# A change to a kernel

A Trainium2 kernel in Tile. Each change is traced through the code before it is run; then its result is given, and at the end why.

## The inputs

From the reference program:

~~~python
D_MODEL = 1024
BATCH = 1
SEQ = 256
DEPTH = 1
N_META = 16
BLOCK = 128
LEAD_PAD = BLOCK - N_META
SB_HEAD_DIM = 64
SB_WIDTH = D_MODEL // 2
SB_HEADS = SB_WIDTH // SB_HEAD_DIM
HG_HEAD_DIM = 128
HG_WIDTH = D_MODEL - SB_WIDTH
HG_HEADS = HG_WIDTH // HG_HEAD_DIM
MIX_WIDTH = SB_WIDTH + HG_WIDTH
IN_SPLITS = [SB_WIDTH, SB_WIDTH, SB_WIDTH, HG_WIDTH, HG_WIDTH, HG_WIDTH, HG_WIDTH]
IN_PROJ_WIDTH = sum(IN_SPLITS)
N_GROUPS = 4
EXPERTS_PER_GROUP = 8
N_EXPERTS = N_GROUPS * EXPERTS_PER_GROUP
TOP_K_IN_GROUP = 2
EXPERT_FF = D_MODEL // 2
MOE_BLOCK = 128
EPS = 1e-6
DEPTH_2 = 2
N_MEM = 256
HEAD_DIM = 64
MAIN_W = 3 * D_MODEL // 4
N_HEADS = MAIN_W // HEAD_DIM
MEM_HEADS = 4
MEM_W = D_MODEL - MAIN_W
MEM_HEAD_DIM = MEM_W // MEM_HEADS
MIX_W = MAIN_W + MEM_W
NSA_KV_HEADS = 1
NSA_KV_W = NSA_KV_HEADS * HEAD_DIM
CMP_LEN = 32
CMP_STRIDE = 16
CMP_HIDDEN = 4 * HEAD_DIM
SLC_BLOCK = 64
SLC_TOPK = 16
WINDOW = 512
NSA_Q_CHUNK = 64
FORCE_SCORE = 1.0e4
MOBA_BLOCK = 256
def setup_inputs(seed=0):
    out = dict(first_inputs(seed))
    for name, value in second_inputs(seed + 1).items():
        if name != "x":
            out[name + "_2"] = value
    return out
def setup_inputs(seed=0):
    import zlib
    import numpy as np
    out = dict(_drawn_inputs(seed))
    spreads = {}
    factors = {'hg_gain': 3.282,
     'g_ffn': 2.777,
     'b_router_group': 7.214,
     'b_router_expert': 6.059,
     'g_final': 2.701,
     'a_cmp_pe_k_2': 8.0,
     'a_cmp_w1_k_2': 3.085,
     'a_cmp_w2_k_2': 3.262,
     'a_cmp_pe_v_2': 6.098,
     'a_w_mem_kv_2': 2.828,
     'b_w_mem_kv_2': 2.88,
     'ffn_conv_b_2': 8.0}
    for name, (base, spread) in spreads.items():
        noise = np.random.default_rng([zlib.crc32(name.encode()), seed]).standard_normal(out[name].shape)
        drawn = base * np.exp(spread * noise) if base else spread * noise
        out[name] = jnp.asarray(drawn.astype(out[name].dtype))
    for name, factor in factors.items():
        out[name] = (out[name] * factor).astype(out[name].dtype)
    return out
~~~

## The kernel

This version passes the check below. Parts that the changes do not touch are left out, as marked.

~~~python
from contextlib import ExitStack
import numpy as np
import concourse.bass as bass
import concourse.tile as tile
from concourse import mybir
F32 = mybir.dt.float32
F32R = mybir.dt.float32r
I32 = mybir.dt.int32
U32 = mybir.dt.uint32
AF = mybir.ActivationFunctionType
ALU = mybir.AluOpType
AX = mybir.AxisListType
# ... lines 13 to 19 stand in the diff
def shape_consts():
    p = np.arange(128)[:, None] % 64
# ... lines 22 to 30 left out
    K = Ctx()
    nc = K.nc = tc.nc
    K.tc, K.I, K.out, K.tap = tc, I, out, tap
    def mm(o, a, b, start, stop):
        return nc.tensor.matmul(o, a, b, start=start, stop=stop, skip_group_check=True)
    def bank():
        return K.psp.tile([128, 512], F32, name="ps", tag="ps")
    def wtile():
        return K.ring.tile([128, 4096], F32, name="wt", tag="wt")
    def rpow(dst, src, scale, eps, on=nc.gpsimd):
        n = dst.shape[-1]
        on.tensor_scalar(out=dst, in0=src, scalar1=scale, scalar2=eps, op0=ALU.mult, op1=ALU.add)
        return nc.gpsimd.tensor_tensor(out=dst, in0=dst, in1=K.mhalf[:, 0:n], op=ALU.pow).ins
    def split(src, dims, dst=None, on=nc.vector):
        wh, wl = dst or (K.wsp.tile([128, 1024], F32R, name=n, tag=n) for n in ("wh", "wl"))
        n = 1
        for d in dims:
            n *= d
        wh, wl = [t[:, 0:n].rearrange("p (a b) -> p a b", a=dims[0]) for t in (wh, wl)]
        with ExitStack() as es:
            if K.nbehind:
                K.nbehind -= 1
                for i in K.behind:
                    es.enter_context(tc.issue_after(i))
            nc.scalar.copy(wh, src)
            on.tensor_tensor(out=wl, in0=src, in1=wh.bitcast(F32), op=ALU.subtract)
        return wh, wl
    def pulse(n, ps=None):
        ps = ps or bank()
        for _ in range(n):
            mm(ps[:, 384:512], K.ident, K.ident, True, True)
    K.nbehind = 0
    K.pulse = pulse
    K.mm, K.bank, K.wtile, K.rpow, K.split = mm, bank, wtile, rpow, split
    return K
def mixer(K):
    nc, tc, I, tap, mm, bank, rpow, split = K.nc, K.tc, K.I, K.tap, K.mm, K.bank, K.rpow, K.split
    ident, epsr, h = K.ident, K.epsr, K.h
    V = nc.vector
# ... lines 70 to 72 left out
    a1 = p2.enter_context(tc.tile_pool(name="a1", bufs=1))
    early = ExitStack()
    e1 = early.enter_context(tc.tile_pool(name="e1", bufs=1))
    meta = e1.tile([16, D], F32, name="meta")
    xin = I["x"][0].rearrange("(t p) d -> p t d", p=128)
    nc.sync.dma_start(h[:, 0], xin[:, 0])
    nc.scalar.dma_start(meta, I["meta_tokens"])
    nc.scalar.dma_start(h[:, 1], xin[:, 1])
    nc.scalar.preload_act_table_set("sigmoid_and_others")
# ... lines 82 to 90 stand in the diff
    quarters = [w_in[:, :, 512 * s + 128 * c:512 * s + 128 * c + 128] if s not in (2, 5) else
                w_in[:, 2 * c:2 * c + 2, 512 * s:512 * s + 512] for s in (4, 3, 6, 0, 1, 2, 5) for c in range(4)]
    quarters += [w_out[:, k:k + 1] for k in W_OUT]
    qtile = K.wtile()
    views, loads = [], []
    def refill():
        n = len(views)
        if n < len(quarters):
            q = quarters[n]
# ... lines 100 to 117 stand in the diff
                            fill=0.0, base=0, channel_multiplier=1)
    negone = a1.tile([128, 128], F32, name="negone")
    V.memset(negone, -1.0)
    bd64 = a1.tile([128, 128], F32, name="bd64")
# ... lines 122 to 128 left out
    metri = a1.tile([128, 128], F32, name="metri")
    V.memset(metri, 0.0)
    am = a1.tile([128, 8, 32], F32, name="am")
    V.memset(am, 0.0)
# ... lines 133 to 144 stand in the diff
    def parts():
        pend.append(next(stream))
        return pend.pop(0)
    an = e1.tile([128, 2, D], F32, name="an")
    mq = e1.tile([16, D], F32, name="mq")
    ssq, rstd = ([a1.tile([128, 1], F32, name=f"{n}{t}") for t in range(3)] for n in ("ssq", "rstd"))
    V.memset(ssq[2], 1.0)
    gmix = a1.tile([128, 8], F32, name="gmix")
    par = a1.tile([128, 24], F32, name="par")
    sbg = par[:, 8:12]
# ... lines 155 to 190 stand in the diff
                                       in1=ah[:, k].bitcast(F32), op0=ALU.mult, op1=ALU.subtract)
    begun = ExitStack()
    for i in (a, b):
        begun.enter_context(tc.issue_after(i.ins))
    with tc.issue_after(K.late):
        for j in range(4):
            nc.gpsimd.affine_select(out=metri[32 * j:32 * j + 32, 32 * j:32 * j + 32],
                                    in_=negone[32 * j:32 * j + 32, 0:32], pattern=[[-1, 32]],
                                    compare_op=ALU.is_ge, fill=0.0, base=0, channel_multiplier=1)
            nc.gpsimd.affine_select(out=metri[32 * j:32 * j + 32, 32 * j:32 * j + 32],
                                    in_=metri[32 * j:32 * j + 32, 32 * j:32 * j + 32], pattern=[[0, 32]],
# ... lines 202 to 231 stand in the diff
            po = bank()
            for k in range(8):
                mm(po[:, 0:n], wh[:, k], ah[:, k, c0:], k == 0, False)
# ... lines 235 to 240 stand in the diff
        V.memset(dstm, 0.0)
        po = [bank() for _ in range(2)]
        pm = bank()
        for kp in range(4):
            (wh, wl), wt = parts()
            for kk in range(2):
                k = 2 * kp + kk
                for t in range(2):
                    ts = slice(16 + 128 * t, 144 + 128 * t)
# ... lines 250 to 269 left out
    def evac_f(c, po):
        s1 = a3.tile([128, 272], F32, name="s1", tag="kq", bufs=2)
        nc.scalar.activation(lf[:, c], po, AF.Sigmoid)
        nc.scalar.activation(s1, po, AF.Sigmoid, scale=-1.0)
        V.tensor_scalar(out=hkm[:, c], in0=s1[:, 0:16], scalar1=omlb[:, c:c + 1], scalar2=None, op0=ALU.mult)
        V.tensor_scalar(out=hk[:, c], in0=s1[:, 16:272], scalar1=omlb[:, c:c + 1], scalar2=None, op0=ALU.mult)
    last = []
    def evac_silu(dst):
        def f(c, po):
# ... lines 279 to 290 stand in the diff
    behind.enter_context(tc.issue_after(getattr(tab, "ins", tab)))
    hv = a4.tile([128, 2, 512], F32, name="hv", tag="hv")
    hvm = a4.tile([128, 4, 128], F32, name="hvm")
    kmA = a3.tile([128, 4, 32], F32, name="kmA")
    kmB = a3.tile([128, 4, 32], F32, name="kmB")
# ... lines 296 to 299 left out
    def hg_scan():
        for c in range(4):
            nc.scalar.activation(lf[:, c], lf[:, c], AF.Ln, scale=omlb[:, c:c + 1], bias=lb[:, c:c + 1])
            for (dst, o, n) in ((bcm[:, c], 0, 16), (bc[:, c, 0:128], 16, 128), (bc[:, c, 128:256], 144, 128)):
                V.tensor_tensor_scan(out=dst, data0=ones[:, 0:n], data1=lf[:, c, o:o + n], initial=0.0,
                                     op0=ALU.mult, op1=ALU.add)
    def hg_inter():
# ... lines 307 to 313 stand in the diff
        nc.scalar.activation(dec.unsqueeze(2), bc[:, :, 127:128], AF.Exp)
        V.tensor_tensor(out=kmB[:, :, 0:16], in0=kmA[:, :, 0:16], in1=dec.unsqueeze(2).to_broadcast([128, 4, 16]),
                        op=ALU.mult)
        qi = st["qi"] = a3.tile([128, 4, 256], F32, name="qi", tag="kq", bufs=2)
        nc.scalar.activation(qi, bc, AF.Exp)
        V.tensor_tensor(out=qi, in0=qi, in1=hq, op=ALU.mult)
        kx = st["kx"] = a2.tile([128, 4, 128], F32, name="kx", tag="spe")
        V.tensor_tensor(out=kx, in0=bc[:, :, 127:128].to_broadcast([128, 4, 128]), in1=bc[:, :, 0:128], op=ALU.subtract)
        nc.scalar.activation(kx, kx, AF.Exp)
        V.tensor_tensor(out=kx, in0=kx, in1=hk[:, :, 0:128], op=ALU.mult)
# ... lines 324 to 400 left out
        V.scalar_tensor_tensor(out=s[:, 0:n], in0=z, scalar=0.0, in1=e, op0=ALU.max, op1=ALU.add)
# ... lines 402 to 404 left out
        nc.gpsimd.affine_select(out=v, in_=v, pattern=[[0, 2], [1, 128]], compare_op=ALU.is_gt,
                                fill=0.0, base=0, channel_multiplier=-1)
# ... lines 407 to 452 left out
                w = a2.tile([128, 512], F32, name="wA", tag="wA")
# ... lines 454 to 456 left out
                w = a2.tile([128, 512], F32, name="wB", tag="wB")
# ... lines 458 to 463 left out
    def sb_pv(qd):
        def f():
            wA, wB = st["w", qd]
            qs = US[qd]
            ob = bank()
            for i in range(2):
# ... lines 470 to 474 left out
                for u in range(2):
                    hd = 2 * c + u
                    mm(o_[u][:, 128:256], sv[:, 1, 64 * hd:64 * hd + 64], wB[u][:, 128 * i:128 * i + 128], False, False)
                for u in range(2):
                    mm(o_[u], svm[qs, c, 64 * u:64 * u + 64], wB[u][qs, ci], False, True)
# ... lines 480 to 492 stand in the diff
             [lev_mm(5), sb_z(1), lambda: sb_pv(0)()()], [lev_prep(6)],
             [lev_mm(6), lev_mm(7), hg_done, sb_corr(1)], [sb_exp(1), hg_scores]]
    proj_T(16, lambda c, po: nc.scalar.mul(qT[:, c], po, 0.125))
# ... lines 496 to 501 left out
    rest = [hg_pv(0), hg_pv(1)]
    rest.pop(0)()
    rest.append(sb_pv(1)())
# ... lines 505 to 535 stand in the diff
    K.wsp1.close()
def norm_mix(nc, bank, mm, pool, ob, avg, epsr, gains, gate, mixh, mixl, c0):
    sq = pool.tile([128, 512], F32, name="sq", tag="spe")
    nc.scalar.activation(sq, ob, AF.Square)
    def rest():
        ms = bank()
        mm(ms, avg, sq, True, True)
        rs = pool.tile([128, 512], F32, name="rs", tag="sps", bufs=4)
        nc.scalar.activation(rs, ms, AF.Ln, bias=epsr)
        nc.scalar.activation(rs, rs, AF.Exp, scale=-0.5)
        for i in range(2):
            s = slice(256 * i, 256 * i + 256)
            nc.vector.scalar_tensor_tensor(out=rs[:, s], in0=ob[:, s], scalar=gains[i], in1=rs[:, s], op0=ALU.mult, op1=ALU.mult)
        r3 = rs.rearrange("p (a b) -> p a b", a=2)
        if gate is not None:
            nc.vector.tensor_tensor(out=r3, in0=r3, in1=gate, op=ALU.mult)
        nc.scalar.copy(mixh[:, c0:c0 + 2], r3)
        nc.vector.tensor_tensor(out=mixl[:, c0:c0 + 2], in0=r3, in1=mixh[:, c0:c0 + 2].bitcast(F32), op=ALU.subtract)
# ... lines 554 to 556 left out
BOOST = 5
def expert_stream(K):
    nc, I = K.nc, K.I
    wg_d, wu_d, wd_d = (I[n][0] for n in ("w_expert_gate", "w_expert_up", "w_expert_down"))
# ... lines 561 to 563 left out
    for g in range(8):
        for kk in range(4):
# ... lines 566 to 570 left out
        if g in (1, 3):
            w = I["a_w_mem_kv_2" if g == 1 else "b_w_mem_kv_2"]
            seq.append(w[0].rearrange("(k p) f -> p k f", p=128))
    tiles = []
    def fetch(n):
        while len(tiles) < min(n, len(seq)):
# ... lines 577 to 583 stand in the diff
                t = K.spare.tile([128, 4096], F32, name="st", tag="st")
            else:
                t = K.wtile()
            v = t[:, 0:s.shape[1] * s.shape[2]].rearrange("p (a b) -> p a b", a=s.shape[1])
            if i < len(seq) - 1:
                nc.sync.dma_start(v, s)
            else:
                for hs in (slice(0, 512), slice(512, 1024)):
                    K.last_load = nc.sync.dma_start(v[:, :, hs], s[:, :, hs])
            tiles.append(v)
    pos = [0]
    def take():
        fetch(pos[0] + 1)
# ... lines 597 to 602 stand in the diff
    wg_d, wu_d, wd_d = (I[n][0] for n in ("w_expert_gate", "w_expert_up", "w_expert_down"))
    es = ExitStack()
    K.sp = K.ctx.enter_context(tc.tile_pool(name="sp", bufs=1))
# ... lines 606 to 652 stand in the diff
    def sm(name, n, dt=F32, pool=None):
        return (pool or mpre).tile([128, 2, n], dt, name=name)
    gl, el = lg[:, :, 0:4], lg[:, :, 4:36]
    gmax = sm("gmax", 1)
    V.tensor_reduce(out=gmax, in_=gl, axis=AX.X, op=ALU.max)
    ge = sm("ge", 4)
    V.tensor_tensor(out=ge, in0=gl, in1=gmax.to_broadcast([128, 2, 4]), op=ALU.subtract)
    nc.scalar.activation(ge, ge, AF.Exp)
    pg = sm("pg", 1)
    V.tensor_reduce(out=pg, in_=ge, axis=AX.X, op=ALU.add)
    V.reciprocal(pg, pg)
    gi = sm("gi", 4)
    V.tensor_tensor(out=gi, in0=gl, in1=gmax.to_broadcast([128, 2, 4]), op=ALU.is_lt)
    V.scalar_tensor_tensor(out=gi, in0=gi, scalar=100.0, in1=iota[:, 0:4].unsqueeze(1).to_broadcast([128, 2, 4]),
                           op0=ALU.mult, op1=ALU.add)
    gsel = sm("gsel", 1)
    V.tensor_reduce(out=gsel, in_=gi, axis=AX.X, op=ALU.min)
    goh = sm("goh", 4)
    V.tensor_tensor(out=goh, in0=iota[:, 0:4].unsqueeze(1).to_broadcast([128, 2, 4]), in1=gsel.to_broadcast([128, 2, 4]),
                    op=ALU.not_equal)
    em = sm("em", 32)
    for t in range(2):
        V.scalar_tensor_tensor(out=em[:, t].rearrange("p (g e) -> p g e", g=4),
                               in0=goh[:, t].unsqueeze(2).to_broadcast([128, 4, 8]), scalar=-1e30,
                               in1=el[:, t].rearrange("p (g e) -> p g e", g=4), op0=ALU.mult, op1=ALU.add)
# ... lines 678 to 680 left out
        V.max(out=v8[:, t], in_=em[:, t])
        V.max_index(out=i8[:, t], in_max=v8[:, t], in_values=em[:, t])
# ... lines 683 to 686 left out
    V.tensor_tensor(out=e2, in0=v8[:, :, 1:2], in1=v8[:, :, 0:1], op=ALU.subtract)
    nc.scalar.activation(e2, e2, AF.Exp)
    V.tensor_scalar(out=gt[:, :, 0:1], in0=e2, scalar1=1.0, scalar2=None, op0=ALU.add)
    V.reciprocal(gt[:, :, 0:1], gt[:, :, 0:1])
    V.tensor_tensor(out=gt[:, :, 0:1], in0=gt[:, :, 0:1], in1=pg, op=ALU.mult)
    V.tensor_tensor(out=gt[:, :, 1:2], in0=gt[:, :, 0:1], in1=e2, op=ALU.mult)
    oh = sm("oh", 64, pool=mp)
    oh4 = oh.rearrange("p t (j e) -> p t j e", j=2)
    for t in range(2):
        V.tensor_tensor(out=oh4[:, t], in0=iota[:, 0:32].unsqueeze(1).to_broadcast([128, 2, 32]),
                        in1=idx[:, t].unsqueeze(2).to_broadcast([128, 2, 32]), op=ALU.is_equal)
    ohs = sm("ohs", 32)
    V.tensor_tensor(out=ohs, in0=oh4[:, :, 0], in1=oh4[:, :, 1], op=ALU.add)
# ... lines 700 to 709 left out
        V.tensor_tensor(out=rk[:, t].rearrange("p (j e) -> p j e", j=2), in0=oh4[:, t],
                        in1=pr[:, 32 * t:32 * t + 32].unsqueeze(1).to_broadcast([128, 2, 32]), op=ALU.mult)
    rank = sm("rank", 2)
    V.tensor_reduce(out=rank, in_=rk.rearrange("p t (j e) -> p t j e", j=2), axis=AX.X, op=ALU.add)
    nofit = sm("nofit", 2, pool=mp)
    V.tensor_scalar(out=nofit, in0=rank, scalar1=float(CAP), scalar2=4096.0, op0=ALU.is_ge, op1=ALU.mult)
    slot = mp.tile([128, 2, 2], F32, name="slot")
    V.scalar_tensor_tensor(out=slot, in0=idx, scalar=float(CAP), in1=rank, op0=ALU.mult, op1=ALU.add)
    slotted = V.tensor_tensor(out=slot, in0=slot, in1=nofit, op=ALU.add)
    gate = mp.tile([128, 2, 2], F32, name="gate")
    V.tensor_copy(gate, gt)
    tap("slot", slot)
    tap("gate", gate)
# ... lines 723 to 762 stand in the diff
                        for hf in range(2):
                            hs_ = h[:, t, 512 * hf:512 * hf + 512]
                            V.scalar_tensor_tensor(out=hs_, in0=py[t][hf], scalar=gcol, in1=hs_, op0=ALU.mult, op1=ALU.add)
    def gather(b):
        s = slot
        if b:
            s = m2.tile([128, 2, 2], F32, name="sb", tag="sb")
            V.tensor_scalar(out=s, in0=slot, scalar1=-256.0 * b, scalar2=None, op0=ALU.add)
        ohb = m2.tile([128, 2, 256], F32R, name="ohb", tag="ohb")
        gw = m2.tile([128, 2, 256], F32, name="gw", tag="gw")
        tmp = m2.tile([128, 2, 256], F32, name="tmp", tag="tmp")
        for t in range(2):
            V.tensor_scalar(out=tmp[:, t], in0=iota, scalar1=s[:, t, 0:1], scalar2=None, op0=ALU.is_equal)
            picked = V.scalar_tensor_tensor(out=ohb[:, t], in0=iota, scalar=s[:, t, 1:2], in1=tmp[:, t],
# ... lines 777 to 784 stand in the diff
            V.scalar_tensor_tensor(out=gw[:, t], in0=tmp[:, t], scalar=gate[:, t, 0:1], in1=gw[:, t],
# ... lines 786 to 804 left out
        ps = bank()
# ... lines 806 to 813 left out
    V.tensor_reduce(out=cmax, in_=pc[:, 0:32], axis=AX.X, op=ALU.max)
    over = mp.tile([128, 1], I32, name="over")
    V.tensor_scalar(out=over, in0=cmax, scalar1=float(CAP), scalar2=None, op0=ALU.is_gt)
    gov = mp.tile([128, 2, 32], F32, name="gov")
    V.scalar_tensor_tensor(out=nofit, in0=nofit, scalar=1.0 / 4096, in1=gt, op0=ALU.mult, op1=ALU.mult)
    for t in range(2):
        V.tensor_tensor(out=rk[:, t].rearrange("p (j e) -> p j e", j=2), in0=oh4[:, t],
                        in1=nofit[:, t].unsqueeze(2).to_broadcast([128, 2, 32]), op=ALU.mult)
    V.tensor_tensor(out=gov, in0=rk[:, :, 0:32], in1=rk[:, :, 32:64], op=ALU.add)
    cur = None
    for g in range(8):
# ... lines 825 to 829 left out
        for kk in range(4):
            for j in range(2):
                w = take()
                for c in range(2):
                    k = 2 * kk + c
# ... lines 835 to 840 stand in the diff
        if g2 == 1 and g < 7:
            nxt = gather(g // 2 + 1)
        hs = K.m2b.tile([128, 512], F32, name="hs", tag="hs")
        nc.scalar.activation(hs, pgu[0], AF.Silu)
        V.tensor_tensor(out=hs, in0=hs, in1=pgu[1], op=ALU.mult)
# ... lines 846 to 848 left out
        hT = K.m2b.tile([128, 4, 128], F32, name="hT", tag="hT")
# ... lines 850 to 869 left out
        for hf in range(2):
            nc.scalar.copy(ye[:, hf], pd[hf])
        for t in range(2):
            for hf in range(2):
# ... lines 874 to 882 stand in the diff
    def tail(first):
# ... lines 884 to 887 left out
        junk = m2.tile([128, 8, 256], F32, name="fjunk", tag="xe")
# ... lines 889 to 897 left out
        def factor(t):
            f = fr[:, t:t + 1]
            V.scalar_tensor_tensor(out=f, in0=ss[:, t, 1:2], scalar=1.0 / D, in1=ss[:, t, 0:1], op0=ALU.mult, op1=ALU.add)
            K.late = nc.gpsimd.tensor_tensor(out=f, in0=f, in1=K.mhalf[:, 0:1], op=ALU.pow).ins
            V.tensor_scalar(out=dg[:, t, 0:128], in0=ident, scalar1=f, scalar2=None, op0=ALU.mult)
# ... lines 903 to 967 left out
        K.behind = [a.ins, b.ins]
# ... lines 969 to 974 left out
NH = 12
DFF = 2816
NF = 22
LEAD = 5
# ... lines 979 to 986 left out
    oh = np.zeros((33, 384), np.float32)
# ... lines 988 to 997 left out
def early_loads(K, gffT):
    nc, I, rs = K.nc, K.I, K.rs
    K.wr = rs.tile([128, 8, 36], F32, name="wr")
    nc.gpsimd.dma_start(K.wr[:, :, 0:4], I["w_router_group"][0].rearrange("(k p) e -> p k e", p=128))
    nc.gpsimd.dma_start(K.wr[:, :, 4:36], I["w_router_expert"][0].rearrange("(k p) e -> p k e", p=128))
    for k in range(8):
        nc.gpsimd.tensor_scalar(out=K.wr[:, k], in0=K.wr[:, k], scalar1=gffT[:, k:k + 1], scalar2=None, op0=ALU.mult)
    K.br = rs.tile([128, 36], F32, name="br")
    nc.gpsimd.dma_start(K.br[:, 0:4], I["b_router_group"].to_broadcast([128, 4]))
    nc.gpsimd.dma_start(K.br[:, 4:36], I["b_router_expert"].to_broadcast([128, 32]))
    K.gfx = K.con.tile([128, 8], F32, name="gfx")
    nc.gpsimd.dma_start(K.gfx.rearrange("p (k c) -> p k c", c=2), I["g_ffn"][0].rearrange("(k p c) -> p k c", p=128, c=2))
    K.gfT = K.con.tile([128, 8], F32, name="gfT")
    nc.vector.tensor_copy(K.gfT, gffT)
    K.pe = rs.tile([32, 128], F32, name="pe")
    nc.gpsimd.dma_start(K.pe[0:16], I["a_cmp_pe_k_2"][0].rearrange("(j l) d -> j (l d)", l=2))
    nc.gpsimd.dma_start(K.pe[16:32], I["a_cmp_pe_v_2"][0].rearrange("(j l) d -> j (l d)", l=2))
    K.cn = rs.tile([128, 2, 128], F32, name="cn")
    for i in range(2):
        nc.gpsimd.dma_start(K.cn[0:66, i], I["ffn_conv_w_2"][i].rearrange("w (c p) -> (w c) p", p=128))
        nc.gpsimd.dma_start(K.cn[66:88, i], I["ffn_conv_b_2"][i:i + 1].rearrange("o (c p) -> (o c) p", p=128))
# ... lines 1019 to 1025 stand in the diff
    rl = a1.tile([33, NH], F32R, name="rl")
    nc.vector.tensor_copy(rh, rb)
    nc.vector.tensor_tensor(out=rl, in0=rb, in1=rh.bitcast(F32), op=ALU.subtract)
# ... lines 1029 to 1035 stand in the diff
    nc, bank, ident, con = K.nc, K.bank, K.ident, K.con
    K.swap = con.tile([128, 128], F32, name="swap")
    with K.tc.issue_after(K.late):
        nc.gpsimd.tensor_copy(K.swap[:, 0:64], ident[:, 64:128])
# ... lines 1040 to 1104 left out
def second(K, tail):
# ... lines 1106 to 1137 left out
    K.lnp = es.enter_context(tc.tile_pool(name="lnp", bufs=1, side="right"))
    s2 = es.enter_context(tc.tile_pool(name="s2", bufs=2))
# ... lines 1140 to 1227 left out
    def final_norm(po, gb, bb):
        ov = K.out.rearrange("(t p) d -> p t d", p=128)
        for t in range(2):
            st = s2.tile([128, 2, 6], F32, name="bst", tag="bst")
            for hf in range(2):
                s = h[:, t, HF[hf]]
                V.scalar_tensor_tensor(out=s, in0=s, scalar=ALPHA, in1=po[t][hf], op0=ALU.mult, op1=ALU.add)
                V.bn_stats(out=st[:, hf], in_=s)
            mv = s2.tile([128, 2], F32, name="bmv", tag="bmv")
# ... lines 1237 to 1246 stand in the diff
        for hf in range(2):
            for ah, al, wh, wl in parts:
                mm(po[t][hf], ah[:, ts], wh[:, hf], first, False)
                mm(po[t][hf], al[:, ts], wh[:, hf], False, False)
                mm(po[t][hf], ah[:, ts], wl[:, hf], False, last and ah is parts[-1][0])
    tiles = {}
    def chunk(i, f):
# ... lines 1254 to 1259 left out
        wa, wb, wo = tiles[i, q]
# ... lines 1261 to 1268 left out
    def layer(i, before):
        ls = ExitStack()
        at = ls.enter_context(tc.tile_pool(name="at", bufs=1))
# ... lines 1272 to 1668 left out
    def ffn(i, before):
        fs = ExitStack()
        s3 = fs.enter_context(tc.tile_pool(name="s3", bufs=2))
# ... lines 1672 to 1741 left out
def build(tc, I, out, tap=None):
# ... lines 1743 to 1745 left out
    with ctx:
        con = K.con = ctx.enter_context(tc.tile_pool(name="con", bufs=1))
# ... lines 1748 to 1752 left out
        K.ident = con.tile([128, 128], F32, name="ident")
        nc.gpsimd.memset(K.ident, 1.0)
        nc.gpsimd.affine_select(out=K.ident, in_=K.ident, pattern=[[1, 128]], compare_op=ALU.is_equal,
                                fill=0.0, base=0, channel_multiplier=-1)
        K.epsr = con.tile([128, 1], F32, name="epsr")
        nc.vector.memset(K.epsr, EPS)
        K.mhalf = con.tile([128, 4], F32, name="mhalf")
# ... lines 1760 to 1766 stand in the diff
        second(K, moe(K))
_INS = [
    'x', 'meta_tokens', 'lb_logits', 'g_mix', 'w_in', 'sb_gain', 'hg_gain', 'w_out', 'g_ffn', 'w_router_group',
# ... lines 1770 to 1790 left out
~~~

## The check

Each version is built for the chip and then run in the instruction-level simulator with its race detector on. The run must end, and the outputs must be finite and agree with the reference within bounds. A version can fail by a data race, a semaphore race, a deadlock, NaN or inf, wrong values, a read of memory that it has not written, or a refusal by the build. The simulator fills memory that was never written with NaN and refuses most reads of bytes that still belong to an earlier tile. Tile gives a tile its slot at its first write; tiles of one tag take their slots in the order in which the code first writes them, while other ready work may be reordered; a deadlock over slots is found when the kernel is built.

## Change 1, to the kernel above

~~~diff
--- before.py
+++ after.py
@@ -13,7 +13,8 @@
 PSUM = bass.MemoryType.PSUM
 DRAM = bass.MemoryType.DRAM
 D = 1024
-PA, PB = 24, 6
+AHEAD = (18, 21, 23, 25)
+POOLED = (0, 12, 14, 16)
 EPS = 1e-6
 LEVELS = (64, 32, 16, 8, 4, 2, 1)
 W_OUT = (0, 1, 4, 5, 6, 7, 2, 3)
@@ -82,9 +83,7 @@
     expert_stream(K)
     gm = e1.tile([8, 128], F32, name="gm")
     nc.sync.dma_start(gm, I["g_mix"].rearrange("o (c p) -> (o c) p", p=128))
-    prm = e1.tile([24, 128], F32, name="prm")
     rb = a1.tile([33, NH], F32, name="rb")
-    oh = e1.tile([33, 384], F32, name="oh")
     V.memset(rb, 1e30)
     w_in = I["w_in"][0].rearrange("(k p) f -> p k f", p=128)
     w_out = I["w_out"][0].rearrange("(k p) f -> p k f", p=128)
@@ -100,18 +99,8 @@
             v = qtile[:, 1024 * (n % 4):1024 * (n % 4) + 1024].rearrange("p (a b) -> p a b", a=q.shape[1])
             loads.append(nc.sync.dma_start(v, q))
             views.append(v)
-    def small(dst, src):
-        nc.sync.dma_start(dst, src.rearrange("o (c p) -> (o c) p", p=128))
-    refill()
-    refill()
-    small(prm[0:8], I["lb_logits"])
-    refill()
-    small(prm[8:12], I["sb_gain"])
-    small(prm[12:16], I["hg_gain"])
-    small(prm[16:24], I["g_ffn"])
-    refill()
-    nc.sync.dma_start(rb[0:32], I["rel_bias_2"])
-    nc.sync.dma_start(oh, I["c_rel"])
+    for _ in range(4):
+        refill()
     negtri = a1.tile([128, 128], F32, name="negtri")
     nc.gpsimd.memset(negtri, -1.0)
     nc.gpsimd.affine_select(out=negtri, in_=negtri, pattern=[[-1, 128]], compare_op=ALU.is_ge,
@@ -133,12 +122,12 @@
     def weights():
         for n in range(28):
             v = views[n]
-            yield split(v, v.shape[1:], on=nc.gpsimd if n == 0 else V), v
+            yield split(v, v.shape[1:], on=nc.gpsimd if n in POOLED else V), v
             if n < 20:
                 refill()
-            if n in (18, 21, 24):
+            if n in AHEAD:
                 with tc.issue_after(loads[-1].ins):
-                    K.fetch(n // 3 - 5)
+                    K.fetch(AHEAD.index(n) + 1)
         yield None
     stream = weights()
     pend = []
@@ -155,36 +144,33 @@
     hgg = par[:, 12:16]
     ah = a0.tile([128, 8, 272], F32R, name="ah")
     al = a0.tile([128, 8, 272], F32R, name="al")
-    ohr = a1.tile([33, 384], F32R, name="ohr")
     def factor(t):
         return rpow(rstd[t], ssq[t], 1.0 / D, EPS, V)
     def scale(t):
         V.tensor_scalar(out=an[:, t], in0=h[:, t], scalar1=rstd[t], scalar2=None, op0=ALU.mult)
     with tc.manual_schedule():
-        K.pulse(PA)
+        pss = [bank() for _ in range(8)]
+        pp = pss[7][:, 272:280]
+        K.pulse(12, pss[7])
         V.tensor_tensor_reduce(out=mq, in0=meta, in1=meta, scale=1.0, scalar=0.0, op0=ALU.mult, op1=ALU.add,
                                accum_out=ssq[2][0:16])
-        factor(2)
         for t in range(2):
             nc.scalar.activation(an[:, t], h[:, t], AF.Square, accum_out=ssq[t])
         factor(0)
-        V.tensor_scalar(out=meta, in0=meta, scalar1=rstd[2][0:16], scalar2=None, op0=ALU.mult)
-        pp = bank()
-        nc.tensor.transpose(pp[:, 0:8], gm, ident[0:8, 0:8])
-        V.tensor_copy(gmix, pp[:, 0:8])
+        factor(2)
         scale(0)
         K.late = factor(1)
+        nc.tensor.transpose(pp, gm, ident[0:8, 0:8])
+        V.tensor_copy(gmix, pp)
+        V.tensor_scalar(out=meta, in0=meta, scalar1=rstd[2][0:16], scalar2=None, op0=ALU.mult)
         scale(1)
         pend.append(next(stream))
-        pss = [bank() for _ in range(8)]
         for t in range(2):
             for k in range(8):
-                ks = slice(128 * k, 128 * k + 128)
-                if t == 0:
-                    nc.tensor.transpose(pss[k][:, 0:16], meta[:, ks], ident[0:16, 0:16])
-                nc.tensor.transpose(pss[k][:, 16 + 128 * t:144 + 128 * t], an[:, t, ks], ident)
+                nc.tensor.transpose(pss[k][:, 16 + 128 * t:144 + 128 * t], an[:, t, 128 * k:128 * k + 128], ident)
             if t == 0:
-                K.pulse(PB, pss[7])
+                for k in range(8):
+                    nc.tensor.transpose(pss[k][:, 0:16], meta[:, 128 * k:128 * k + 128], ident[0:16, 0:16])
         for k in range(8):
             a = nc.scalar.activation(ah[:, k], pss[k][:, 0:272], AF.Copy, scale=gmix[:, k:k + 1])
             b = V.scalar_tensor_tensor(out=al[:, k], in0=pss[k][:, 0:272], scalar=gmix[:, k:k + 1],
@@ -202,30 +188,43 @@
                                     compare_op=ALU.is_ge, fill=0.0, base=15, channel_multiplier=-1)
     am_ = nc.gpsimd.tensor_tensor(out=am[:, :, 0:16], in0=ah[:, :, 0:16].bitcast(F32), in1=al[:, :, 0:16].bitcast(F32),
                                   op=ALU.add)
-    pp = bank()
-    nc.tensor.transpose(pp[:, 0:24], prm, ident[0:24, 0:24])
-    V.tensor_copy(par, pp[:, 0:24])
-    V.tensor_copy(ohr, oh)
     early.close()
-    with tc.issue_after(getattr(am_, "ins", am_)):
-        early_loads(K, par[:, 16:24])
     mixh, mixl = ah[:, :, 16:272], al[:, :, 16:272]
     a2 = p2.enter_context(tc.tile_pool(name="a2", bufs=2))
+    prm = a2.tile([24, 128], F32, name="prm", tag="wA")
+    oh = a2.tile([33, 384], F32, name="oh", tag="wB")
+    ohr = a2.tile([33, 384], F32R, name="ohr", tag="wA")
+    tb = a2.tile([NH, 384], F32, name="tb", tag="wB")
+    for o, n, src in ((0, 8, "lb_logits"), (8, 4, "sb_gain"), (12, 4, "hg_gain"), (16, 8, "g_ffn")):
+        nc.sync.dma_start(prm[o:o + n], I[src].rearrange("o (c p) -> (o c) p", p=128))
+    nc.sync.dma_start(rb[0:32], I["rel_bias_2"])
+    nc.sync.dma_start(oh, I["c_rel"])
+    K.boost, K.boostp = ExitStack(), []
+    def boost(n):
+        K.boostp += n * [K.boost.enter_context(tc.tile_pool(name=f"boost{len(K.boostp)}", bufs=n, side="right"))]
+    boost(1)
     p3, p4 = ExitStack(), ExitStack()
     a3 = p3.enter_context(tc.tile_pool(name="a3", bufs=1, side="right"))
     a4 = p4.enter_context(tc.tile_pool(name="a4", bufs=1))
     lbx = a1.tile([128, 4], F32, name="lbx")
     lb = a1.tile([128, 4], F32, name="lb")
     omlb = a1.tile([128, 4], F32, name="omlb")
-    V.tensor_tensor(out=lbx, in0=par[:, 0:4], in1=par[:, 4:8], op=ALU.subtract)
-    nc.scalar.activation(lb, lbx, AF.Sigmoid)
-    V.tensor_scalar(out=omlb, in0=lb, scalar1=-1.0, scalar2=1.0, op0=ALU.mult, op1=ALU.add)
-    work = [[] for _ in range(11)] + [[lambda: biases(K, a1, rb, ohr)]]
+    def parameters():
+        pp = bank()
+        nc.tensor.transpose(pp[:, 0:24], prm, ident[0:24, 0:24])
+        V.tensor_copy(par, pp[:, 0:24])
+        V.tensor_tensor(out=lbx, in0=par[:, 0:4], in1=par[:, 4:8], op=ALU.subtract)
+        nc.scalar.activation(lb, lbx, AF.Sigmoid)
+        V.tensor_scalar(out=omlb, in0=lb, scalar1=-1.0, scalar2=1.0, op0=ALU.mult, op1=ALU.add)
+        V.tensor_copy(ohr, oh)
+        with tc.issue_after(getattr(am_, "ins", am_)):
+            early_loads(K, par[:, 16:24])
+    work = [[] for _ in range(11)] + [[lambda: biases(K, a1, rb, ohr, tb)]]
     def fill():
         if work:
             for f in work.pop(0):
                 f()
-    def proj_T(c0, evac):
+    def proj_T(c0, evac, first=None):
         n = 272 - c0
         for c in range(4):
             (wh, wl), _ = parts()
@@ -235,6 +234,8 @@
                 mm(po[:, 0:n], wh[:, k], al[:, k, c0:], False, False)
             for k in range(8):
                 mm(po[:, 0:n], wl[:, k], ah[:, k, c0:], False, k == 7)
+            if first and c == 0:
+                first()
             evac(c, po[:, 0:n])
             fill()
     def proj_N(dst, dstm):
@@ -279,12 +280,11 @@
             last.append(nc.scalar.activation(dst[:, c], po, AF.Sigmoid))
             V.tensor_tensor(out=dst[:, c], in0=dst[:, c], in1=po, op=ALU.mult)
         return f
-    proj_T(0, evac_f)
+    proj_T(0, evac_f, parameters)
     proj_T(16, evac_silu(hq))
     proj_T(16, evac_silu(sg))
     cmk = a3.tile([128, 7, 64], F32, name="cmk")
     nc.sync.dma_start(cmk, I["c_lev"].rearrange("p (l j) -> p l j", l=7))
-    begun.close()
     with tc.issue_after(getattr(last[-1], "ins", last[-1])):
         tab = nc.scalar.preload_act_table_set("natural_log_exp_and_others")
     behind = ExitStack()
@@ -307,7 +307,7 @@
         dec = a3.tile([128, 4], F32, name="dec")
         V.memset(kmA, 0.0)
         V.memset(kmB, 0.0)
-        em = a3.tile([128, 4, 16], F32, name="em")
+        em = a2.tile([128, 4, 16], F32, name="em", tag="wB")
         V.tensor_tensor(out=em, in0=bcm[:, :, 15:16].to_broadcast([128, 4, 16]), in1=bcm, op=ALU.subtract)
         nc.scalar.activation(em, em, AF.Exp)
         V.tensor_tensor(out=kmA[:, :, 0:16], in0=hkm, in1=em, op=ALU.mult)
@@ -480,13 +480,10 @@
             return norm_mix(nc, bank, mm, a2, ob, bd64, epsr, [sbg[:, 2 * qd + i:2 * qd + i + 1] for i in range(2)],
                             None, mixh, mixl, 2 * qd)
         return f
-    def boost(n):
-        K.boostp.append((K.boost.enter_context(tc.tile_pool(name=f"boost{len(K.boostp)}", bufs=n, side="right")), n))
     def hg_done():
         p3.close()
-        K.boost, K.boostp = ExitStack(), []
         boost(1)
-        K.fetch(4)
+        K.fetch(5)
     work += [[hg_scan], [hg_inter], [hg_inter_mm, lev_prep(0)], [lev_mm(0)],
              [lev_prep(1)], [lev_mm(1), lev_prep(2)], [lev_mm(2)], [lev_prep(3)],
              [sb_z(0), lev_mm(3)], [lev_prep(4)], [lev_mm(4), sb_corr(0)], [lev_prep(5), sb_exp(0)],
@@ -505,31 +502,35 @@
     rest.pop(0)()
     p4.close()
     boost(1)
-    K.fetch(5)
+    K.fetch(6)
     rest.pop(0)()
     behind.close()
+    begun.close()
     p2.close()
     prepare_small(K)
     po = [[bank() for _ in range(2)] for _ in range(2)]
     parts = {}
     for n, k in enumerate(W_OUT):
-        parts[k] = split(views[28 + n].rearrange("p a (b c) -> p (a b) c", b=2), (2, 512))
+        dst = [K.mpre.tile([128, 1024], F32R, name=f"wo{x}", tag=f"wo{x}") for x in "hl"] if n == 7 else None
+        parts[k] = split(views[28 + n].rearrange("p a (b c) -> p (a b) c", b=2), (2, 512), dst)
         refill()
         if n == 3:
-            boost(BOOST - 2)
+            boost(BOOST - 3)
             K.fetch(3 + BOOST)
+            router = router_logits(K)
         for t in (range(2) if n < 6 else () if n == 6 else (0, 1)):
-            for k_ in (W_OUT[6:] if n == 7 else (k,)):
-                wh, wl = parts[k_]
-                ts = slice(128 * t, 128 * t + 128)
-                for hf in range(2):
+            ts = slice(128 * t, 128 * t + 128)
+            for hf in range(2):
+                for k_ in (W_OUT[6:] if n == 7 else (k,)):
+                    wh, wl = parts[k_]
                     mm(po[t][hf], mixh[:, k_, ts], wh[:, hf], k_ == W_OUT[0], False)
                     mm(po[t][hf], mixl[:, k_, ts], wh[:, hf], False, False)
                     mm(po[t][hf], mixh[:, k_, ts], wl[:, hf], False, k_ == W_OUT[7])
-    for t in range(2):
-        for hf in range(2):
-            hs = slice(512 * hf, 512 * hf + 512)
-            V.tensor_tensor(out=h[:, t, hs], in0=h[:, t, hs], in1=po[t][hf], op=ALU.add)
+            if n == 7:
+                for hf in range(2):
+                    hs = slice(512 * hf, 512 * hf + 512)
+                    V.tensor_tensor(out=h[:, t, hs], in0=h[:, t, hs], in1=po[t][hf], op=ALU.add)
+                router(t)
     tap("h", h)
     K.fetch(4 + BOOST)
     p1.close()
@@ -577,7 +578,7 @@
             i = len(tiles)
             s = seq[i]
             if 3 <= i < 3 + BOOST:
-                t = K.boostp[min(i - 3, 2)][0].tile([128, 4096], F32, name="bt", tag="bt")
+                t = K.boostp[i - 3].tile([128, 4096], F32, name="bt", tag="bt")
             elif i == K.RING + BOOST + 4:
                 t = K.m2b.tile([128, 4096], F32, name="st", tag="st")
             elif i == K.RING + BOOST:
@@ -597,6 +598,43 @@
         pos[0] += 1
         return tiles[pos[0] - 1]
     K.take, K.fetch = take, fetch
+def router_logits(K):
+    nc, tc, mm, bank, h = K.nc, K.tc, K.mm, K.bank, K.h
+    V = nc.vector
+    K.pre = ExitStack()
+    mpre = K.mpre = K.pre.enter_context(tc.tile_pool(name="mpre", bufs=1, side="right"))
+    K.rstd = K.rs.tile([128, 2], F32, name="mrstd")
+    K.tri = mpre.tile([128, 128], F32, name="tri")
+    nc.gpsimd.memset(K.tri, 1.0)
+    nc.gpsimd.affine_select(out=K.tri, in_=K.tri, pattern=[[1, 128]], compare_op=ALU.is_gt, fill=0.0, base=0,
+                            channel_multiplier=-1)
+    K.one = mpre.tile([128, 128], F32, name="one")
+    V.memset(K.one, 1.0)
+    K.lg = mpre.tile([128, 2, 36], F32, name="lg")
+    ssq = [mpre.tile([128, 2], F32, name=f"mssq{hf}") for hf in range(2)]
+    def logits(t):
+        hT, junk = (K.wsp.tile([128, 1024], F32R, name=n, tag=n).bitcast(F32) for n in ("wh", "wl"))
+        s0, s1, r = ssq[0][:, t:t + 1], ssq[1][:, t:t + 1], K.rstd[:, t:t + 1]
+        for hf in range(2):
+            hs = slice(512 * hf, 512 * hf + 512)
+            nc.scalar.activation(junk[:, hs], h[:, t, hs], AF.Square, accum_out=ssq[hf][:, t:t + 1])
+            if hf == 0:
+                nc.gpsimd.tensor_scalar(out=s0, in0=s0, scalar1=1.0 / D, scalar2=EPS, op0=ALU.mult, op1=ALU.add)
+            ps = bank()
+            for k in range(4):
+                nc.tensor.transpose(ps[:, 128 * k:128 * k + 128], h[:, t, 512 * hf + 128 * k:512 * hf + 128 * k + 128],
+                                    K.ident)
+            if hf:
+                nc.scalar.copy(hT[:, hs], ps)
+            else:
+                V.tensor_copy(hT[:, hs], ps)
+        V.scalar_tensor_tensor(out=r, in0=s1, scalar=1.0 / D, in1=s0, op0=ALU.mult, op1=ALU.add)
+        nc.gpsimd.tensor_tensor(out=r, in0=r, in1=K.mhalf[:, 0:1], op=ALU.pow)
+        pl = bank()
+        for k in range(8):
+            K.last = mm(pl[:, 0:36], hT[:, 128 * k:128 * k + 128], K.wr[:, k], k == 0, k == 7)
+        V.scalar_tensor_tensor(out=K.lg[:, t], in0=pl[:, 0:36], scalar=r, in1=K.br, op0=ALU.mult, op1=ALU.add)
+    return logits
 def moe(K):
     nc, tc, I, tap, mm, bank, rpow, take = K.nc, K.tc, K.I, K.tap, K.mm, K.bank, K.rpow, K.take
     ident, h = K.ident, K.h
@@ -606,47 +644,23 @@
     mp = es.enter_context(tc.tile_pool(name="mp", bufs=1))
     K.spare = mp
     K.fetch(K.RING + BOOST + 1)
-    pre = ExitStack()
-    mpre = pre.enter_context(tc.tile_pool(name="mpre", bufs=1))
+    pre, mpre = K.pre, K.mpre
     V = nc.vector
     iota = mp.tile([128, 8 * CAP], F32, name="iota")
     nc.gpsimd.iota(iota, pattern=[[1, 8 * CAP]], base=0, channel_multiplier=0, allow_small_or_imprecise_dtypes=True)
-    tri = mpre.tile([128, 128], F32, name="tri")
-    nc.gpsimd.memset(tri, 1.0)
-    nc.gpsimd.affine_select(out=tri, in_=tri, pattern=[[1, 128]], compare_op=ALU.is_gt, fill=0.0, base=0,
-                            channel_multiplier=-1)
-    one = mpre.tile([128, 128], F32, name="one")
-    V.memset(one, 1.0)
-    junk = mpre.tile([128, D], F32, name="mjunk")
-    ssq = mpre.tile([128, 2], F32, name="mssq")
-    rstd = mp.tile([128, 2], F32, name="mrstd")
+    tri, one, lg, rstd = K.tri, K.one, K.lg, K.rstd
     mh = K.sp.tile([128, 2, D], F32R, name="mh", tag="xh")
     ml = K.sp.tile([128, 2, D], F32R, name="ml", tag="xl")
-    hT = mpre.tile([128, 8, 256], F32, name="mhT")
-    for t in range(2):
-        for hf in range(2):
-            ps = bank()
-            for k in range(4):
-                nc.tensor.transpose(ps[:, 128 * k:128 * k + 128], h[:, t, 512 * hf + 128 * k:512 * hf + 128 * k + 128], ident)
-            o = hT[:, 4 * hf:4 * hf + 4, 128 * t:128 * t + 128]
-            if hf:
-                V.tensor_copy(o, ps.rearrange("p (a b) -> p a b", a=4))
-            else:
-                nc.scalar.copy(o, ps.rearrange("p (a b) -> p a b", a=4))
-        nc.scalar.activation(junk, h[:, t], AF.Square, accum_out=ssq[:, t:t + 1])
-        rpow(rstd[:, t:t + 1], ssq[:, t:t + 1], 1.0 / D, EPS)
-    lg = mpre.tile([128, 2, 36], F32, name="lg")
     HV = [(slice(None), t, slice(512 * hf, 512 * hf + 512)) for t in range(2) for hf in range(2)]
     for o in HV:
         nc.scalar.activation(mh[o], h[o], AF.Copy, scale=rstd[:, o[1]:o[1] + 1])
+    tap("lg", lg)
+    with tc.issue_after(K.last.ins):
+        K.pulse(10)
     for t in range(2):
-        pl = bank()
-        for k in range(8):
-            a = mm(pl[:, 0:36], hT[:, k, 128 * t:128 * t + 128], K.wr[:, k], k == 0, k == 7)
-        V.scalar_tensor_tensor(out=lg[:, t], in0=pl[:, 0:36], scalar=rstd[:, t:t + 1], in1=K.br, op0=ALU.mult, op1=ALU.add)
-    tap("lg", lg)
-    with tc.issue_after(a.ins):
-        K.pulse(10)
+        o, x = HV[2 * t + 1], mpre.tile([128, 1024], F32, name="mx", tag=("woh", "wol")[t])[:, 0:512]
+        nc.gpsimd.tensor_scalar(out=x, in0=h[o], scalar1=rstd[:, t:t + 1], scalar2=None, op0=ALU.mult)
+        nc.gpsimd.tensor_tensor(out=ml[o], in0=x, in1=mh[o].bitcast(F32), op=ALU.subtract)
     def rest(o):
         V.scalar_tensor_tensor(out=ml[o], in0=h[o], scalar=rstd[:, o[1]:o[1] + 1], in1=mh[o].bitcast(F32),
                                op0=ALU.mult, op1=ALU.subtract)
@@ -723,40 +737,38 @@
     pre.close()
     ms = ExitStack()
     m2 = ms.enter_context(tc.tile_pool(name="m2", bufs=1))
-    def overflow():
+    def overflow(w):
         flag = nc.values_load(over[0:1, 0:1], min_val=0, max_val=1)
-        def tmp(tag):
-            return K.wsp.tile([128, 1024], F32R, name=tag, tag=tag).bitcast(F32)
+        mT = w[:, 0:2048].rearrange("p (k t) -> p k t", k=8)
+        wg, wu = (w[:, 2048 + 1024 * i:3072 + 1024 * i] for i in range(2))
+        k8 = "p (k f) -> p k f"
         with tc.If(flag != 0):
             with tc.tile_pool(name="ov", bufs=1) as ov:
-                mT = [tmp("wh").rearrange("p (k t) -> p k t", k=4) for _ in range(2)]
+                py = [[bank() for _ in range(2)] for _ in range(2)]
+                pz = bank()
                 for t in range(2):
-                    m = tmp("wh")
-                    V.tensor_tensor(out=m, in0=mh[:, t].bitcast(F32), in1=ml[:, t].bitcast(F32), op=ALU.add)
+                    V.tensor_tensor(out=wg, in0=mh[:, t].bitcast(F32), in1=ml[:, t].bitcast(F32), op=ALU.add)
                     for k in range(8):
-                        ps = bank()
-                        nc.tensor.transpose(ps[:, 0:128], m[:, k * 128:(k + 1) * 128], ident)
-                        V.tensor_scalar(out=mT[k // 4][:, k % 4, 128 * t:128 * t + 128], in0=ps[:, 0:128],
+                        ps = py[k % 2][k // 2 % 2]
+                        nc.tensor.transpose(ps[:, 0:128], wg[:, k * 128:(k + 1) * 128], ident)
+                        V.tensor_scalar(out=mT[:, k, 128 * t:128 * t + 128], in0=ps[:, 0:128],
                                         scalar1=K.gfT[:, k:k + 1], scalar2=None, op0=ALU.mult)
                 with tc.For_i(0, NE, 1) as e:
-                    py = [[bank() for _ in range(2)] for _ in range(2)]
                     for f in range(4):
                         fs = slice(128 * f, 128 * f + 128)
-                        wg, wu = [tmp("wl").rearrange("p (k f) -> p k f", k=8) for _ in range(2)]
-                        wd = tmp("wl")
-                        nc.sync.dma_start(wg, wg_d[bass.ds(e, 1), :, fs].rearrange("o (k p) f -> p (o k) f", p=128))
-                        nc.sync.dma_start(wu, wu_d[bass.ds(e, 1), :, fs].rearrange("o (k p) f -> p (o k) f", p=128))
-                        nc.sync.dma_start(wd, wd_d[bass.ds(e, 1), fs].rearrange("o p f -> (o p) f"))
-                        pz = bank()
-                        for j, w in ((0, wg), (1, wu)):
+                        for x, d in ((wg, wg_d), (wu, wu_d)):
+                            nc.sync.dma_start(x.rearrange(k8, k=8),
+                                              d[bass.ds(e, 1), :, fs].rearrange("o (k p) f -> p (o k) f", p=128))
+                        for j, x in ((0, wg), (1, wu)):
                             for k in range(8):
-                                mm(pz[:, 256 * j:256 * j + 256], w[:, k], mT[k // 4][:, k % 4], k == 0, k == 7)
-                        hs = ov.tile([128, 256], F32, name="ohs_")
+                                mm(pz[:, 256 * j:256 * j + 256], x.rearrange(k8, k=8)[:, k], mT[:, k], k == 0, k == 7)
+                        nc.sync.dma_start(wg, wd_d[bass.ds(e, 1), fs].rearrange("o p f -> (o p) f"))
+                        hs = wu[:, 0:256]
                         nc.scalar.activation(hs, pz[:, 0:256], AF.Silu)
                         V.tensor_tensor(out=hs, in0=hs, in1=pz[:, 256:512], op=ALU.mult)
                         for t in range(2):
                             for hf in range(2):
-                                mm(py[t][hf], hs[:, 128 * t:128 * t + 128], wd[:, 512 * hf:512 * hf + 512], f == 0, f == 3)
+                                mm(py[t][hf], hs[:, 128 * t:128 * t + 128], wg[:, 512 * hf:512 * hf + 512], f == 0, f == 3)
                     for t in range(2):
                         gcol = ov.tile([128, 1], F32, name="gcol")
                         V.tensor_copy(gcol, gov[:, t, bass.ds(e, 1)])
@@ -777,8 +789,8 @@
                                             op0=ALU.is_equal, op1=ALU.add)
         if b == 0:
             with tc.issue_after(picked.ins):
-                for o in sorted(HV, key=lambda o: o[2].start):
-                    rest(o)
+                for t in range(2):
+                    rest(HV[2 * t])
         for t in range(2):
             V.tensor_scalar(out=gw[:, t], in0=iota, scalar1=s[:, t, 1:2], scalar2=gate[:, t, 1:2],
                             op0=ALU.is_equal, op1=ALU.mult)
@@ -835,6 +847,9 @@
                     for e in range(4):
                         mm(pgu[j][32 * e:32 * e + 32], xe[:, k, 128 * g2 + 32 * e:128 * g2 + 32 * e + 32],
                            w[:, e, 512 * c:512 * c + 512], k == 0, k == 7)
+                if g == kk == j == 0:
+                    overflow(w.rearrange("p a b -> p (a b)"))
+                    tc.no_sync_barrier()
         if g == 0:
             later_pools(K)
             K.m2b = ms.enter_context(tc.tile_pool(name="m2b", bufs=1, side="right"))
@@ -874,9 +889,6 @@
                 add(t, hf, weigh(t, hf))
         if g == 0:
             prepare_mem(K, take())
-        if g == 2:
-            K.fetch(41)
-            overflow()
         if g in (1, 3):
             K.mem_kv(take(), g // 2)
     w = take()
@@ -1019,7 +1031,7 @@
         for j, name in enumerate(("ln1_g_2", "ln1_b_2", "ln2_g_2", "ln2_b_2")):
             nc.gpsimd.dma_start(K.cn[88 + 8 * j:96 + 8 * j, i], I[name][i:i + 1].rearrange("o (c p) -> (o c) p", p=128))
         nc.gpsimd.dma_start(K.cn[120:128, i], I["g_final"].rearrange("(c p) -> c p", p=128))
-def biases(K, a1, rb, ohr):
+def biases(K, a1, rb, ohr, tb):
     nc, mm, bank = K.nc, K.mm, K.bank
     K.scratch = K.dram.tile([NH, 128, 384], F32, name="skew")
     rh = a1.tile([33, NH], F32R, name="rh")
@@ -1029,7 +1041,6 @@
     ps = bank()
     mm(ps[0:NH, 0:384], rh, ohr, True, False)
     mm(ps[0:NH, 0:384], rl, ohr, False, True)
-    tb = a1.tile([NH, 384], F32, name="tb")
     nc.vector.tensor_copy(tb, ps[0:NH, 0:384])
     nc.scalar.dma_start(K.scratch, tb.unsqueeze(1).to_broadcast([NH, 128, 384]))
 def prepare_small(K):
@@ -1237,10 +1248,17 @@
             V.bn_aggr(out=mv, in_=st)
             rs = s2.tile([128, 1], F32, name="brs", tag="brs")
             rpow(rs, mv[:, 1:2], 1.0, LN_EPS, V)
+            cuts = HF if t == 0 else (HF[0], slice(512, 768), slice(768, 1024))
             for hs in HF:
                 s = h[:, t, hs]
                 V.scalar_tensor_tensor(out=s, in0=s, scalar=mv[:, 0:1], in1=gb[:, hs], op0=ALU.subtract, op1=ALU.mult)
-                V.scalar_tensor_tensor(out=s, in0=s, scalar=rs, in1=bb[:, hs], op0=ALU.mult, op1=ALU.add)
+            for hs in cuts:
+                s = h[:, t, hs]
+                if t == 0:
+                    nc.scalar.mul(s, s, rs)
+                    nc.gpsimd.tensor_tensor(out=s, in0=s, in1=bb[:, hs], op=ALU.add)
+                else:
+                    V.scalar_tensor_tensor(out=s, in0=s, scalar=rs, in1=bb[:, hs], op0=ALU.mult, op1=ALU.add)
                 nc.sync.dma_start(ov[:, t, hs], s)
     def natural(po, parts, first, last, t):
         ts = slice(128 * t, 128 * t + 128)
@@ -1760,7 +1778,7 @@
         nc.gpsimd.memset(K.mhalf, -0.5)
         K.ctx = ctx
         K.wsp1 = ExitStack()
-        K.wsp = K.wsp1.enter_context(tc.tile_pool(name="wsp1", bufs=3))
+        K.wsp = K.wsp1.enter_context(tc.tile_pool(name="wsp1", bufs=2))
         K.small = ExitStack()
         K.rs = K.small.enter_context(tc.tile_pool(name="rs", bufs=1, side="right"))
         mixer(K)
~~~

### Trace

1. The hunks, in order.
- Constants: `PA, PB` give way to `AHEAD`, `POOLED`.
- `prm`, `oh`, `ohr`, `tb` move to `a2` under tags `wA`/`wB`; their DMAs move after `early.close()`.
- `weights()`: GpSimd does the subtract for n in `POOLED`; `K.fetch(1..4)` at n = 18, 21, 23, 25.
- Manual schedule: eight banks taken first; `pp` is columns 272:280 of `pss[7]`; `factor` calls reordered.
- `boost(1)` opens early; `parameters()` runs inside the first `proj_T`; `em` moves to tag `wB`.
- `begun.close()` moves to just before `p2.close()`; fetch counts 4, 5 become 5, 6.
- The `w_out` loop gets `dst` in `K.mpre` at n = 7 and calls `router(t)`.
- `boostp` becomes a flat list.
- `router_logits` is new: `hT`, `junk` come from `K.wsp` as `F32R` tiles with `.bitcast(F32)`.
- `moe`: half of `ml` moves to GpSimd.
- `overflow(w)` reuses a weight tile and is called at g = kk = j = 0.
- `final_norm` splits work; `wsp1` drops from 3 to 2 bufs.

2. Tags `wA`/`wB`, two slots each. `wA`: `prm` (slot 1, DMA), `ohr` (slot 2, in `parameters`), then the attention `w` tiles. `prm` is last read by the transpose in `parameters`, `ohr` by `biases` at fill 12. `wB`: `oh` (slot 1), `tb` (slot 2, fill 12), `em` (fill 14) takes the slot of `oh`, released after `V.tensor_copy(ohr, oh)`. `ohr` and `oh` sit on different tags, so that copy needs no slot it holds itself. No cycle.

3. Is `omlb` written before `evac_f` reads it? `if first and c == 0: first()` stands above `evac(c, ...)`, so yes. `rb` is loaded before `biases`. `par` is first read inside `parameters`.

4. Opening PSUM. `pss[7]` receives the pulse in 384:512, the `gm` transpose in 272:280, then transposes in 0:272. The Trainium skill, page "PSUM — Partial Sum Buffer", says a first matmul clears written-bits and leaves data alone; nothing here accumulates, so `V.tensor_copy(gmix, pp)` reads intact values. The VectorE read and the later TensorE writes touch one tile, which Tile serializes. `meta` is scaled by `rstd[2]` after `factor(2)` and before its transposes. Eight banks are live, as in the passing version, with no ninth request.

5. `wsp1` with two slots. `parts()` holds split n and prefetches n+1: two live per tag. Split n+1 is traced before the matmuls of n and needs the slot of n−1, whose matmuls are already traced. The generator ends with `yield None`, so nothing is held at the `w_out` loop. There n = 0..5 alternate slots A, B; n = 6 takes A and is held; n = 7 goes to `woh`/`wol` in `mpre`, which exists since n = 3. `router(0)` takes B for `hT` and `junk`, free since n = 5. `router(1)` finds A free at the latest after the t = 1 matmuls, traced above it. The `dst` line leaves B free for `router(0)`.

6. Banks in the router. `po` holds 4; `logits(0)` takes three more while `po[1]` is live; `logits(1)` takes three, the first free and the others released by earlier adds or copies. Accumulation: `start` at k_ = 0, `stop` at `W_OUT[7]` = 3, and the loop order still ends each bank on k_ = 3.

7. `boostp`. One pool, one pool, one pool, then `boost(2)` adds the same pool twice: five entries for i − 3 = 0..4. Fetches 4, 5, 6, 8 reach i = 3, 4, 5, 7, each after its pool opens. Ring tiles: `qtile` plus i = 0, 1, 2, the same count as before. Pool stacking on the right side and the SBUF total depend on lines left out.

8. Router arithmetic. `s0` becomes sum0/D + EPS, `r` = s1/D + s0, then power −0.5: the same rstd. `hT[:, 128k:128k+128]` holds feature chunk k for token tile t, since `hs` places four chunks per half. `h` is updated on the lines just above `router(t)`. `ml`: `HV[1]`, `HV[3]` on GpSimd, `HV[0]`, `HV[2]` by `rest`; all four quarters are written. GpSimd touches SBUF only.

9. Operand types in the router. `hT` and `junk` are tiles declared `F32R`, written through an `F32` view by `V.tensor_copy`, `nc.scalar.copy` and the Square activation, and `hT` is read as an `F32` stationary operand against `F32` `K.wr`. The passing `overflow` had `tmp(tag)` with the same construct, but its matmul operands there were also `F32` views written as `F32`, so producer and consumer types match in both. Here the slots alternate with real `F32R` matmul operands, each a separate tile with its own writer. The Trainium skill does not say that such a view is refused; the printed lines show consistent types.

10. `overflow(w)`. `w` is [128, 4, 1024] flattened to 4096 columns: `mT` 0:2048, `wg` 2048:3072, `wu` 3072:4096. The matmuls of j = 0 that read `w` are traced before the call, so the overwrite follows them on the same tile. Inside: `pz[:, 0:256]` finishes its group before j = 1 starts and only loses bits. `hs` overwrites `wu` after its matmuls; `wg` is reloaded with the down weights after the gate matmuls, and reloaded at the next f after the `py` matmuls, all on one tracked tile. `over`, `gov`, `mh`, `ml` are written above the g loop, `gather(0)` being needed for `xe`.

11. Banks across the branch. The block takes five banks while `pgu[0]` and `pgu[1]` belong to the outer code: seven of eight. `pgu[0]` is an open accumulation group (k = 0, 1 done), and two live tiles never share a bank, so its bits survive. `pgu[1]` gets its slot at its first write, after the block. Whether other banks are live at this point (`ps` in lines 805 to 813, `pc`) is not fully printed; `pc` is last read by the `cmax` reduce above. The old body used `K.wsp`; the new one allocates only `gcol` in SBUF, and `later_pools` opens afterwards.

12. Work ordered around the block. An `If` is scheduled as one unit, and slots freed only by later code would block it. Beside `gcol` it asks for no SBUF slot; prefetch DMAs traced earlier wait on ring slots outside it. The removed `K.fetch(41)` only prefetched; `take()` fetches on demand.

13. `begun.close()` late adds order-only edges to the last opening evacuations, which are traced earlier than everything behind them; no cycle follows.

14. `final_norm`: t = 0 computes (s − mean)·gb, times `rs` on ScalarE with a per-partition operand, plus `bb` on GpSimd; t = 1 cuts cover 0:512, 512:768, 768:1024. Every column is stored once.

15. No printed line leads to a failure. The open points are the SBUF total with `boost0` and `mpre` opened earlier, offset by 8 KiB per partition from `wsp1` and by tag sharing, and the `F32R` views. The riskiest new access is the overwrite of `w` in `overflow` beside the open `pgu[0]` group, closed by the call standing after the matmul loop over `c` and `e`. The forecast is a pass.

Verdict before the run: it passes the check (chance of passing: 62 in 100).

### Result

The version passed the check.

## Why change 1 passed

A near version deadlocked:

~~~text
DeadlockException: Deadlock detected!
Tile ps_2123 (needed by I-2118, BassTileConditionalBlock from kernel.py::745) is waiting for a slot of tag 'ps' (without tag= or offset=, a tile's tag is its name) of pool 'psp' (bufs=8); only 1 of that tag's slots is held (by ps_2094), but this control-flow block can't start until as many are free as its body uses.
Tile sb_3521 (needed by I-3522, InstTensorScalarPtr from kernel.py::782) is waiting for a slot of tag 'sb' (without tag= or offset=, a tile's tag is its name) of pool 'm2' (bufs=1); all of that tag's slots are held by sb_3038.
[cut]
~~~

From that version to this one (the hunks that bear on the fault; 3 others are left out):

~~~diff
--- before.py
+++ after.py
@@ -745,13 +745,14 @@
         with tc.If(flag != 0):
             with tc.tile_pool(name="ov", bufs=1) as ov:
+                py = [[bank() for _ in range(2)] for _ in range(2)]
+                pz = bank()
                 for t in range(2):
                     V.tensor_tensor(out=wg, in0=mh[:, t].bitcast(F32), in1=ml[:, t].bitcast(F32), op=ALU.add)
                     for k in range(8):
-                        ps = bank()
+                        ps = py[k % 2][k // 2 % 2]
                         nc.tensor.transpose(ps[:, 0:128], wg[:, k * 128:(k + 1) * 128], ident)
                         V.tensor_scalar(out=mT[:, k, 128 * t:128 * t + 128], in0=ps[:, 0:128],
                                         scalar1=K.gfT[:, k:k + 1], scalar2=None, op0=ALU.mult)
                 with tc.For_i(0, NE, 1) as e:
-                    py = [[bank() for _ in range(2)] for _ in range(2)]
                     for f in range(4):
                         fs = slice(128 * f, 128 * f + 128)
@@ -759,5 +760,4 @@
                             nc.sync.dma_start(x.rearrange(k8, k=8),
                                               d[bass.ds(e, 1), :, fs].rearrange("o (k p) f -> p (o k) f", p=128))
-                        pz = bank()
                         for j, x in ((0, wg), (1, wu)):
                             for k in range(8):
@@ -850,4 +850,5 @@
                 if g == kk == j == 0:
                     overflow(w.rearrange("p a b -> p (a b)"))
+                    tc.no_sync_barrier()
         if g == 0:
             later_pools(K)
~~~

The easiest place to break was `overflow(w)`, now called at `g == kk == j == 0` while `pgu[0]` is an open accumulation group and holds a `ps` slot. The deciding rule comes from the message: a control-flow block "can't start until as many are free as its body uses". Pool `psp` has `bufs=8` and one slot is held, by `ps_2094` (likely `pgu[0]`), so the body may use at most 7.

The near version called `ps = bank()` in the transpose loop (2 × 8 = 16 tiles), took four `py` tiles and called `pz = bank()` once per f (4 tiles). That is 24 tiles on an 8-slot tag, so the body likely uses all eight slots in turn, one more than the 7 free. The tile count alone does not block: the kernel before the change makes the same 24 and passes. The held slot is released only by code after the block, which likely waits for the block in turn, so neither side moves. In the kernel before the change the same calls stood at `g == 2`, after that trip's matmul groups, likely with no slot held by later work.

This version takes `py` and `pz` once at the top of the block and transposes into `ps = py[k % 2][k // 2 % 2]`: 5 tiles against 7 free slots. The waiting `sb` tile likely follows from the stalled block. The added `tc.no_sync_barrier()` differs too; removing it alone was not run.

The trace in hindsight. Step 11 decided it: five banks in the block beside the outer `pgu` tiles, within eight, with `pgu[1]` unslotted until its first write, which matches the one held slot in the message. Step 12 named the mechanism, a block stalled by slots that only later code frees, but applied it to SBUF tags only. Steps 7 and 11 rested on left-out lines; step 9 had no skill rule behind it. The pass settles that the build accepts the SBUF total, the right-side pool order and the `F32R` tiles viewed as `F32`; chip behaviour was not run.

To carry over. When a `tc.If` block moves to a point where a tile of a shared tag that its body does not use is still live, count the tiles of that tag that the block's body uses (with Python loops unrolled, at most the tag's `bufs`) against the tag's `bufs` minus the slots of such tiles that only later code releases.
